# A change to a kernel

A Trainium2 kernel in raw Bass. Each change is traced through the code before it is run; then its result is given, and at the end why.

## The inputs

From the reference program:

~~~python
D_MODEL = 1024
BATCH = 1
SEQ = 256
DEPTH = 2
GRID_W = 64
CTX_LEN = 256
N_MIXERS = 2
EXPAND = 2
E_HY = EXPAND * D_MODEL
FILTER_EMB = 33
FILTER_WIDTH = 64
DECAY_TARGET = 1e-2
FAST_DECAY_PCT = 0.3
SLOW_DECAY_PCT = 1.5
MAX_DECAY = math.log(DECAY_TARGET) / FAST_DECAY_PCT
MIN_DECAY = math.log(DECAY_TARGET) / SLOW_DECAY_PCT
HEAD_DIM = 128
N_HEADS = (EXPAND * D_MODEL) // HEAD_DIM
N_KV = N_HEADS // 4
GROUP = N_HEADS // N_KV
QD = N_HEADS * HEAD_DIM
KVD = N_KV * HEAD_DIM
ROPE_AXIS_DIM = HEAD_DIM // 2
ROPE_THETA = 10000.0
Q_BLOCK = 128
EPS = 1e-6
W_LRU = D_MODEL // 2
LRU_BLOCKS = 8
LRU_C = 8.0
CONV_K = 4
SSM_HEAD_DIM = 64
SSM_D_INNER = D_MODEL
SSM_HEADS = SSM_D_INNER // SSM_HEAD_DIM
SSM_GROUPS = 2
SSM_STATE = 128
SSM_CHUNK = 128
SSM_CONV_CH = SSM_D_INNER + 2 * SSM_GROUPS * SSM_STATE
ATTN_HEAD_DIM = 64
ATTN_Q_HEADS = (D_MODEL // 2) // ATTN_HEAD_DIM
ATTN_KV_HEADS = 2
WINDOW = 128
ATTN_BLOCK = WINDOW
IN_COLS = sum(_SEG)
PEER_HEADS = 8
def setup_inputs(seed=0):
    out = dict(first_inputs(seed))
    for name, value in second_inputs(seed + 1).items():
        if name != "x":
            out[name + "_2"] = value
    return out
def setup_inputs(seed=0):
    import zlib
    import numpy as np
    out = dict(_drawn_inputs(seed))
    spreads = {}
    factors = {'hy_conv_b': 3.066,
     'hy_fb1': 6.618,
     'hy_fb2': 5.535,
     'hy_fb3': 4.985,
     'hy_freq': 4.307,
     'at_q_g': 7.492,
     'at_k_g': 8.0,
     'rg_conv_b_2': 3.534,
     'rg_ba_2': 64.0,
     'rg_bx_2': 47.316,
     'ssm_conv_b_2': 4.157,
     'ssm_d_2': 6.722,
     'ssm_norm_g_2': 5.216,
     'attn_sinks_2': 8.0}
    for name, (base, spread) in spreads.items():
        noise = np.random.default_rng([zlib.crc32(name.encode()), seed]).standard_normal(out[name].shape)
        drawn = base * np.exp(spread * noise) if base else spread * noise
        out[name] = __import__('jax').numpy.asarray(drawn.astype(out[name].dtype))
    for name, factor in factors.items():
        out[name] = (out[name] * factor).astype(out[name].dtype)
    return out
~~~

## The kernel

This version passes the check below. Parts that the changes do not touch are left out, as marked.

~~~python
from contextlib import ExitStack
import numpy as np
import concourse.bass as bass
from concourse import mybir
ALU = mybir.AluOpType
ACT = mybir.ActivationFunctionType
AX_X = mybir.AxisListType.X
F32 = mybir.dt.float32
F32R = mybir.dt.float32r
U32 = mybir.dt.uint32
P = 128
D = 1024
T = 256
T2 = 2 * T
KT = D // P
DEPTH = 2
CHUNK = 2048
UNITS = 4
UNIT = CHUNK // UNITS
RING = 4
E_HY = 2 * D
ADA_EARLY, ADA_LATE = 8, 16
CT = E_HY // P
HEADS, KV_HEADS = 16, 4
# ... lines 25 to 34 left out
CONST = [("ident", P), ("ones", P), ("iota", P), ("causal", P), ("eps6", 1), ("eps5", 1), ("sel", 2)]
HYC = [("re", 2 * T), ("im", 2 * T), ("sn", 2 * T), ("rex", 2 * P), ("ire", 2 * T), ("iim", 2 * T),
       ("z", T)]
ROPE = [("cos", T), ("sin", T), ("rot", P)]
# ... lines 39 to 44 left out
def columns(table):
    at, out = 0, {}
    for name, n in table:
        out[name] = (at, n)
        at += n
    return out, at
class Uses:
    def __init__(self, n):
        self.n, self.base = n, 0
    def at(self, off, i=0, per=0):
        k = self.base + off
        return k % self.n, (k // self.n + i * (per // self.n) if per else k // self.n)
def program(nc, A, out):
    ctx = ExitStack()
    with ctx:
# ... lines 60 to 65 left out
        def table(name, layout):
            at, n = columns(layout)
            t = sb(name, [P, n])
            return t, {k: t[:, a:a + m] for k, (a, m) in at.items()}
# ... lines 70 to 77 left out
        ident, ones, iota = C["ident"], C["ones"], C["iota"]
        RES, VEC = 2 * KT * T, columns(VEC1)[1]
        ARENA = 38160
# ... lines 81 to 84 left out
        arena = nc.alloc_sbuf_tensor_at("arena", [P, ARENA], F32, offset=base + 4 * RES)
        def arena_r(name, at, words):
            return nc.alloc_sbuf_tensor_at(name, [P, words], F32R, offset=base + 4 * (RES + at))
        vec_t = arena[:, ARENA - VEC:]
        V1 = {k: vec_t[:, a:a + m] for k, (a, m) in columns(VEC1)[0].items()}
        class Carve:
            def __init__(self, at=0, mem=arena):
                self.at, self.mem = at, mem
            def take(self, *shape):
                n = int(np.prod(shape))
                ap = self.mem[:, self.at:self.at + n]
                self.at += n
                assert self.at <= ARENA, self.at
# ... lines 98 to 106 left out
        bank = [ctx.enter_context(nc.psum_tensor(f"bank{b}", [P, 512], F32)) for b in range(8)]
        H1_R = view(arena_r("h1_r", 0, 2 * KT * T2)[:, :], 2 * KT)
        H1_HI, H1_LO = H1_R[:, 0:KT, :], H1_R[:, KT:, :]
        c1 = Carve(2 * KT * T2)
        YG_AT = c1.at
# ... lines 112 to 124 left out
        PR4_AT = c1.at
# ... lines 126 to 132 left out
        end1 = c1.at
        ADAROW = arena[:, YG_AT:YG_AT + ADA_EARLY * 256].rearrange("p (n c) -> p n c", n=ADA_EARLY)
        HF = Carve(YG_AT + 2 * 3072).take(4, T)
        keep = BLOCKS * T + 2 * UNITS * UNIT
        KEEP1 = arena[:, keep:keep + P]
        SILC = arena[:, keep + P:keep + 3 * P].rearrange("p (k s) -> p k s", s=32)
        LROW = arena[:, keep + 3 * P:keep + 5 * P]
# ... lines 140 to 142 left out
        SQ1 = arena[:, 0:KT * T2].rearrange("p (k t) -> p k t", k=KT)
# ... lines 144 to 147 left out
        KR = c2.take(KV_HEADS, T2)
        VR = c2.take(KV_HEADS, T2)
        QR = c2.take(HEADS, T)
        ZG = c2.take(HEADS, T)
        SQA = c2.take(512)
        RSA = c2.take(512)
        QN = c2.take(512)
        RT1 = c2.take(512)
        RT2 = c2.take(512)
        QF = c2.take(512)
        VS = c2.take(4, P)
        PRB = c2.take(4, 512)
        PTR = c2.take(4, 512)
        STAT = c2.take(4, 4)
        rope_at, rope_n = columns(ROPE)
# ... lines 163 to 169 stand in the diff
        SQ = c3.take(KT, T)
        MU = c3.take(T)
        RS = c3.take(T)
        PRJ_AT = c3.at
        PRJ = c3.take(34, T)
        MIX_AT = c3.at
        MIX = c3.take(16, T)
        RG_AT = c3.at
# ... lines 178 to 192 left out
        end3 = c3.at
# ... lines 194 to 203 left out
        G = arena[:, 0:BLOCKS * T].rearrange("p (j t) -> p j t", j=BLOCKS)
        c5 = Carve(0, arena_r("peer_r", BLOCKS * T, 2 * UNITS * UNIT + 4 * T))
        SPLIT = c5.take(UNITS, 2, UNIT)
        GPR = c5.take(2, 2, T)
        GA = Carve(BLOCKS * T + c5.at).take(T)
        c5 = Carve(BLOCKS * T)
        OHA = c5.take(8, P)
        OHB = c5.take(8, P)
        PAIR = c5.take(3, T)
# ... lines 213 to 220 left out
        WK_AT = c6.at
# ... lines 222 to 231 left out
        assert c6.at <= MAIN * T, c6.at
# ... lines 233 to 251 left out
        split_lo = sem("split_lo")
        unit_used = sem("unit_used")
        wide_in = sem("wide_in")
        part_hi = sem("part_hi")
        part_lo = sem("part_lo")
        bank_free = sems("bank_free", 2)
# ... lines 258 to 273 left out
        B = [Uses(1), Uses(1)]
        stored = sem("stored")
        def wide(ap, axis, n):
            shape = list(ap.shape)
            shape.insert(axis, n)
# ... lines 279 to 285 stand in the diff
                       (f"peer{l}", MAIN, 1), (f"post{l}", EARLY // 2, 0)]
        first, uses, at, used = {}, {}, 0, [0, 0]
# ... lines 288 to 294 stand in the diff
            full, rest = divmod(n, RING)
            if full > 1:
                with e.Fori(0, full) as i:
                    for j in range(RING):
                        yield i, j
            else:
                for j in range(full * RING):
                    yield 0, j
            for j in range(rest):
                yield full, j
        def slot_of(name, i, j):
# ... lines 306 to 311 stand in the diff
            s, r = slot_of(name, i, j)
            pe.wait_ge(w_landed[s], 16 * (r + 1))
            return wring[:, s, :]
        def wait_done(e, name, i, j):
            s, r = slot_of(name, i, j)
# ... lines 317 to 330 left out
        SPLIT_PHASES = [(name, n) for name, n, _ in PHASES if name != "ada" and name[:3] != "pre"]
        split_first, at = {}, 0
        for name, n in SPLIT_PHASES:
            split_first[name] = at
            at += n * UNITS
        def unit_of(name, i, q):
            return split_first[name] + UNITS * RING * i + q
        def raw_quarter(name, i, j, q):
            return wring[:, slot_of(name, i, j)[0], q * UNIT:(q + 1) * UNIT]
        def hi_quarter(act, name, i, j, q, n, buf):
            s, r = slot_of(name, i, j)
            act.wait_ge(w_landed[s], 16 * (r + 1))
            act.wait_ge(unit_used, n + 1)
            act.activation(SPLIT[:, buf, 0, :], raw_quarter(name, i, j, q), ACT.Copy).then_inc(split_hi, 1)
        def lo_quarter(v, name, i, j, q, n, buf, last):
            v.wait_ge(split_hi, n + 1)
            v.tensor_tensor(SPLIT[:, buf, 1, :], raw_quarter(name, i, j, q), SPLIT[:, buf, 0, :].bitcast(F32),
                            ALU.subtract).then_inc(split_lo, 1)
# ... lines 349 to 358 left out
        def mm3(pe, out_ap, w_hi, w_lo, x_hi, x_lo, start, stop, **kw):
            pe.matmul(out_ap, w_hi, x_hi, start=start, stop=False, **kw)
            pe.matmul(out_ap, w_hi, x_lo, start=False, stop=False, **kw)
            return pe.matmul(out_ap, w_lo, x_hi, start=False, stop=stop, **kw)
        piece = lambda ap, q: ap[:, 4 * q:4 * q + 4, :]
        def parts_scalar(act, src, hi):
            for q in range(UNITS):
                act.activation(piece(hi, q), piece(src, q), ACT.Copy).then_inc(part_hi, 1)
        def parts_vector(v, src, hi, lo, base):
# ... lines 368 to 388 stand in the diff
                work(0, 0)
            if full > 1:
                with e.Fori(0, full - 1) as i:
                    for j in range(RING):
                        work(i, j + 1)
                        drain(i, j)
            lead = (full - 1) if full > 1 else 0
            for j in range(n - RING * lead):
                if RING * lead + j + 1 < n:
                    work(lead, j + 1)
                drain(lead, j)
        def hi_chunk(act, name):
            def work(i, j):
                for q in range(UNITS):
                    hi_quarter(act, name, i, j, q, unit_of(name, i, UNITS * j + q), q)
            return work
        def hi_rest(act, name):
            work = hi_chunk(act, name)
            for j in range(1, 8):
                work(0, j)
        def lo_chunk(v, name):
            def work(i, j):
                for q in range(UNITS):
                    lo_quarter(v, name, i, j, q, unit_of(name, i, UNITS * j + q), q, q == UNITS - 1)
            return work
        def wait_product(e, name, i, j):
            e.wait_ge(unit_used, unit_of(name, i, UNITS * j + UNITS - 1) + 1 + UNITS)
        def ada_scalar(act):
            act.wait_ge(vec_in, 16)
            act.wait_ge(silc_ready, 1)
            act.activation(SILC[:, :, 0:2], V1["c"].rearrange("p (k s) -> p k s", s=2), ACT.Silu).then_inc(silc_ready, 1)
        def ada_rows_of(pe, ap, w):
            for k in range(KT):
                q = slice(32 * (k % 4), 32 * (k % 4) + 32)
# ... lines 423 to 428 left out
        def ada_tensor(pe):
# ... lines 430 to 434 left out
            for j in range(ADA_EARLY):
                w = wait_chunk(pe, "ada", j // RING, j % RING)
                b, u = bank_of("ada", j // RING, j % RING)
                pe.wait_ge(bank_free[b], u + 1)
                ada_rows_of(pe, bank[b], lambda k: w[:, k * 256:(k + 1) * 256]).then_inc(
                    chunk_done[slot_of("ada", j // RING, j % RING)[0]], 1)
                if j:
                    turn(j - 1)
            turn(ADA_EARLY - 1)
        def ada_bias(v, ap, src, at, n):
            return v.tensor_tensor(ap.rearrange("p (n s) -> p n s", s=2), src.rearrange("p (n s) -> p n s", s=2),
                                   wide(V1["ada_b"][:, at:at + n], 2, 2), ALU.add)
        def ada_scale(v, l):
            v.scalar_tensor_tensor(adag[:, l], adac[:, l, 8:16], 1.0, wide(V1["norm_g"][:, 8 * l:8 * l + 8], 2, 2),
                                   ALU.add, ALU.mult)
        def ada_vector(v):
            for j in range(ADA_EARLY):
                b, _ = bank_of("ada", j // RING, j % RING)
                wait_done(v, "ada", j // RING, j % RING)
                v.tensor_copy(ADAROW[:, j, :], bank[b][:, 0:256]).then_inc(bank_free[b], 1)
                v.drain().then_inc(ada_rows, 1)
            sums_vector(v, 0)
            v.wait_ge(ada_cols, ADA_EARLY)
            ada_bias(v, KEEP1[:, 0:4 * ADA_EARLY], bank[2][:, 0:4 * ADA_EARLY], 0, 2 * ADA_EARLY)
# ... lines 459 to 471 left out
        def rms_scalar(act, l):
# ... lines 473 to 478 left out
            act.activation(H1_HI[:, :, T:T2], TM1[:, :, T:T2], ACT.Copy).then_inc(h_ready, 1)
# ... lines 480 to 484 left out
        def sums_vector(v, l):
# ... lines 486 to 488 left out
            v.tensor_tensor(TM1, X, wide(RS1, 1, KT), ALU.mult).then_inc(rs_ready, 1)
        def rms_vector(v, l):
# ... lines 491 to 495 left out
            v.tensor_copy(H1_HI[:, :, 0:T], TM1[:, :, 0:T])
            v.drain()
            v.tensor_tensor(H1_LO[:, :, 0:T], TM1[:, :, 0:T], H1_HI[:, :, 0:T].bitcast(F32), ALU.subtract)
            v.wait_ge(h_ready, 2 * l + 1)
            v.tensor_tensor(H1_LO[:, :, T:T2], TM1[:, :, T:T2], H1_HI[:, :, T:T2].bitcast(F32),
# ... lines 501 to 573 left out
        def tile_product3(pe, name, i, j, t, width):
            pe.wait_ge(bank_free[t], uses[name][t] + j + RING * i + 1)
            for q in (2 * t, 2 * t + 1):
                pe.wait_ge(split_lo, unit_of(name, i, UNITS * j + q) + 1)
# ... lines 578 to 582 left out
                mm.then_inc(unit_used, 1)
        def wait_tile(e, name, i, j, t):
            e.wait_ge(unit_used, unit_of(name, i, UNITS * j + 2 * t + 1) + 1 + UNITS)
        def hyena_tensor(pe):
# ... lines 587 to 595 left out
                tile_product3(pe, "hy_in", i, 2 * j, 0, T2)
                tile_product3(pe, "hy_in", i, 2 * j, 1, T2)
            def tail(i, j):
# ... lines 599 to 620 left out
                tile_product3(pe, "hy_in", i, 2 * j + 1, 0, T2)
                pe.wait_ge(ada_rows, ADA_EARLY + c + 1)
# ... lines 623 to 628 left out
                tile_product3(pe, "hy_in", i, 2 * j + 1, 1, T2)
# ... lines 630 to 649 left out
        def hyena_scalar(act):
# ... lines 651 to 656 left out
            with act.Fori(0, CT // 2) as i:
                for j in range(2):
# ... lines 659 to 673 left out
                    wait_tile(act, "hy_in", i, 2 * j + 1, 1)
                    act.wait_ge(yg_done, c + 1)
                    act.activation(ZS1, bank[1][:, :], ACT.Silu).then_inc(bank_free[1], 1)
                    act.drain().then_inc(zs_ready, 1)
                    hi(i, 2 * j + 2, 1)
        def two(ap):
            return ap.rearrange("p (s t) -> p s t", s=2)
        def hyena_vector(v):
# ... lines 682 to 687 left out
            def conv(c, q, src):
                o, s = two(CX[:, q, :]), two(src)
# ... lines 690 to 696 left out
            def lo(i, j, part):
                for q in (2 * part, 2 * part + 1):
                    lo_quarter(v, "hy_in", i, j, q, unit_of("hy_in", i, UNITS * j + q), q, q == UNITS - 1)
            lo(0, 0, 0)
            lo(0, 0, 1)
            def head(i, j):
# ... lines 703 to 711 left out
                wait_tile(v, "hy_in", i, 2 * j, 0)
                conv(c, 0, bank[0][:, :]).then_inc(bank_free[0], 1)
                lo(i, 2 * j + 1, 0)
                wait_tile(v, "hy_in", i, 2 * j, 1)
                conv(c, 1, bank[1][:, :]).then_inc(bank_free[1], 1)
                v.drain()
                v.tensor_tensor(U, CX[:, 0, :], CX[:, 1, :], ALU.mult).then_inc(u_ready, 1)
            def tail(i, j):
                c = 2 * i + j
                lo(i, 2 * j + 1, 1)
                wait_tile(v, "hy_in", i, 2 * j + 1, 0)
                conv(c, 2, bank[0][:, :]).then_inc(bank_free[0], 1)
                lo(i, 2 * j + 2, 0)
                v.wait_ge(ada_cols, ADA_EARLY + c + 1)
                late = KEEP1[:, 4 * ADA_EARLY:96].rearrange("p (c n) -> p c n", c=ADA_LATE)
                bias = V1["ada_b"][:, 2 * ADA_EARLY:48].rearrange("p (c n) -> p c n", c=ADA_LATE)
                v.tensor_tensor(late[:, c, :].rearrange("p (n s) -> p n s", s=2),
                                bank[2][:, 256:260].rearrange("p (n s) -> p n s", s=2), wide(bias[:, c, :], 2, 2),
# ... lines 730 to 738 left out
                v.tensor_tensor(pr[0], ur, wide(KSPEC[:, 0:2, :], 2, 2), ALU.mult)
                v.tensor_tensor(pr[1], ui, wide(KSPEC[:, 3:5, :], 2, 2), ALU.mult)
                v.tensor_tensor(pr[2], ur, wide(KSPEC[:, 3:5, :], 2, 2), ALU.mult)
                v.tensor_tensor(pr[3][:, 0], ui[:, 0], wide(KSPEC[:, 2, :], 1, 2), ALU.mult)
                v.tensor_tensor(pr[3][:, 1], ui[:, 1], wide(KSPEC[:, 1, :], 1, 2), ALU.mult).then_inc(uspec_free, 1)
# ... lines 744 to 759 left out
        def add_gated(v, name, l, seqs):
            def add(i, j):
                n = i * RING + j
                b, _ = bank_of(name, i, j)
# ... lines 764 to 768 left out
                a.then_inc(bank_free[b], 1)
            ahead(v, 8, lo_chunk(v, name), add, started=True)
# ... lines 771 to 780 left out
        qsq, qss, qsd, qn_ready, qrot, qf_ready = (sem(n) for n in ("qsq", "qss", "qsd", "qn_ready", "qrot", "qf_ready"))
# ... lines 782 to 792 left out
        def kv_tensor(pe):
            for i, j in turns(pe, 4):
                tile_product3(pe, "kv", i, j, 0, T2)
                tile_product3(pe, "kv", i, j, 1, T2)
        def kv_scalar(act):
            def drain_head(i, g):
                wait_tile(act, "kv", i, g, 0)
                act.activation(KR[:, g, :], bank[0][:, :], ACT.Copy).then_inc(bank_free[0], 1)
                wait_tile(act, "kv", i, g, 1)
                act.activation(VR[:, g, :], bank[1][:, :], ACT.Copy).then_inc(bank_free[1], 1)
            ahead(act, KV_HEADS, hi_chunk(act, "kv"), drain_head)
            hi_chunk(act, "q")(0, 0)
            act.drain()
            for g in range(KV_HEADS):
                act.activation(PRB[:, g, :], KR[:, g, :], ACT.Square).then_inc(ksq, 1)
        def gather(act, name, dst, func, n, started=False):
            def drain_bank(i, j):
                b, _ = bank_of(name, i, j)
                wait_product(act, name, i, j)
                act.activation(dst[:, i * RING + j, :], bank[b][:, :], func).then_inc(bank_free[b], 1)
            ahead(act, n, hi_chunk(act, name), drain_bank, started)
        pairs = lambda ap: ap.rearrange("p (n a) t -> p n (a t)", a=2)
        def prep_tensor(pe):
            for g in range(KV_HEADS):
                pe.wait_ge(ksq, g + 1)
                pe.matmul(bank[2 + g][:, :], ones, PRB[:, g, :], start=True, stop=True).then_inc(kss, 1)
            for g in range(KV_HEADS):
# ... lines 820 to 824 left out
        def turn_tensor(pe):
            for g in range(KV_HEADS):
                pe.wait_ge(kn_ready, g + 1)
                pe.wait_ge(rope_in, 16)
                pe.matmul(bank[2 + g][:, 0:T], RO["rot"], KR[:, g, 0:T], start=True, stop=True).then_inc(krot, 1)
        def prep_scalar(act):
            for g in range(KV_HEADS):
                act.wait_ge(kss, g + 1)
                act.activation(PTR[:, g, :], bank[2 + g][:, :], ACT.Sqrt, scale=1.0 / P, bias=C["eps6"]).then_inc(ksd, 1)
            for g in range(KV_HEADS):
                act.wait_ge(vt_done, g + 1)
                act.activation(VR[:, g, :], bank[6 + g % 2][:, :], ACT.Copy).then_inc(v_ready, 1)
        def prep_vector(v):
            for name, n in (("kv", KV_HEADS), ("q", 8)):
                work = lo_chunk(v, name)
# ... lines 840 to 854 stand in the diff
                v.tensor_tensor(RT1[:, 0:T], KR[:, g, 0:T], RO["cos"], ALU.mult)
# ... lines 856 to 868 stand in the diff
                pe.wait_ge(qsq, n + 1)
# ... lines 870 to 876 stand in the diff
                pe.wait_ge(k_ready, KV_HEADS)
            def pair(g, pp, more):
                n = 2 * g + pp
                pe.wait_ge(qf_ready, n + 1)
                for q in range(4):
                    pe.matmul(bank[4 + q][:, :], QF[:, q * P:(q + 1) * P], KR[:, g, :],
# ... lines 883 to 888 stand in the diff
                        mm = pe.transpose(bank[4 + q][:, k * P:(k + 1) * P], PRB[:, q, k * P:(k + 1) * P], ident)
                    mm.then_inc(pt_done, 1)
                pe.wait_ge(vs_ready, g + 1)
                pe.wait_ge(og_done, 2 * n + 2)
                for a in range(2):
                    pe.wait_ge(pt_ready, 4 * n + 2 * a + 2)
                    for k in range(4):
                        mm = pe.matmul(bank[2 + a][:, 0:T], VS[:, k, :], PTV[:, a, k, :], start=(k == 0), stop=(k == 3))
                    mm.then_inc(pv_done, 1)
                if more:
                    rotate(n + 1)
            head_pairs(pe, first, pair)
        def heads_scalar(act):
            act.drain().then_inc(q_in, 1)
            qr = pairs(QR)
# ... lines 904 to 911 left out
            def pair(g, pp, more):
                n = 2 * g + pp
                if more:
                    square(n + 1)
                for q in range(4):
                    act.wait_ge(nmax_ready, 4 * n + q + 1)
                    act.activation(PRB[:, q, :], bank[4 + q][:, :], ACT.Exp, scale=SCALE, bias=STAT[:, 1, q:q + 1],
                                   accum_out=STAT[:, 2, q:q + 1]).then_inc(p_exp, 1)
                if pp == 0:
                    act.wait_ge(og_done, 2 * n + 2)
# ... lines 922 to 931 stand in the diff
        def heads_vector(v):
            v.sem_inc(og_done, 2)
            v.wait_ge(rope_in, 16)
            v.wait_ge(q_in, 1)
            def normed(n):
                v.wait_ge(qsd, n + 1)
                v.reciprocal(RSA, RSA)
                v.drain()
                v.scalar_tensor_tensor(QN, pairs(QR)[:, n, :], V1["q_g"], RSA, ALU.mult, ALU.mult).then_inc(qn_ready, 1)
                v.drain()
# ... lines 942 to 948 stand in the diff
                v.drain()
                normed(0)
                rotated(0)
            def pair(g, pp, more):
                n = 2 * g + pp
                for q in range(4):
                    v.wait_ge(s_done, 4 * n + q + 1)
                    v.reduce_max(STAT[:, 0, q:q + 1], bank[4 + q][:, :], AX_X)
                    v.drain()
                    v.tensor_scalar(STAT[:, 1, q:q + 1], STAT[:, 0, q:q + 1], -SCALE, None, ALU.mult).then_inc(nmax_ready, 1)
                for q in range(4):
                    v.wait_ge(p_exp, 4 * n + q + 1)
# ... lines 961 to 966 stand in the diff
                    v.wait_ge(pv_done, 2 * n + a + 1)
                    v.tensor_tensor(OG[:, 2 * n + a, :], bank[2 + a][:, 0:T], ZG[:, 2 * n + a, :],
                                    ALU.mult).then_inc(og_done, 1)
                if more:
                    rotated(n + 1)
            head_pairs(v, first, pair)
# ... lines 973 to 992 left out
        def norm_vector(v, q, src, centred, g, b, dst, parts):
            v.drain().then_inc(ln_in, 1)
            v.wait_ge(ln_mu, q + 1)
            v.tensor_tensor(centred, src, wide(MU, 1, KT), ALU.subtract).then_inc(ln_xc, 1)
# ... lines 997 to 999 left out
            v.tensor_tensor(centred, centred, wide(RS, 1, KT), ALU.mult)
# ... lines 1001 to 1004 left out
            if parts:
                split_activations(v, dst, *parts)
# ... lines 1007 to 1044 left out
        def proj_tensor(pe, l):
# ... lines 1046 to 1050 left out
            product3(pe, f"proj{l}", 17, h_hi, h_lo1, T, KT)
        def proj_scalar(act, l):
            name = f"proj{l}"
            def drain_bank(i, j):
                b, _ = bank_of(name, i, j)
                wait_product(act, name, i, j)
                act.activation(PRJ2[:, i * RING + j, :], bank[b][:, :], ACT.Copy).then_inc(bank_free[b], 1)
            ahead(act, 17, hi_chunk(act, name), drain_bank)
# ... lines 1059 to 1107 left out
        def lru_scalar(act, l):
# ... lines 1109 to 1122 left out
            act.activation(PRJ[:, Z0:Z0 + 8, :], PRJ[:, Z0:Z0 + 8, :], ACT.Silu)
# ... lines 1124 to 1126 left out
        def lru_vector(v, l):
            L = LV[l]
            name = f"proj{l}"
            work = lo_chunk(v, name)
# ... lines 1131 to 1134 left out
            for t in range(4):
                work(2, t)
                b, u = bank_of(name, 0, t // 2)
                v.wait_ge(bank_free[b], u + 2)
# ... lines 1139 to 1242 left out
        def ssm_scalar(act, l):
            with act.Fori(0, SSM_GROUPS) as g:
                n = 2 * l + g
                for q in range(2):
                    act.wait_ge(bc_conv, 2 * n + q + 1)
                    act.activation(BC[:, q, :], BC[:, q, :], ACT.Silu).then_inc(bc_ready, 1)
                for t in range(-1, 4):
                    if t < 3:
                        m, par = 4 * n + t + 1, (t + 1) % 2
                        act.wait_ge(x_conv, m + 1)
                        act.activation(XS[:, par, :], CV, ACT.Silu).then_inc(x_ready, 1)
# ... lines 1254 to 1265 left out
        def ssm_vector(v, l):
# ... lines 1267 to 1273 left out
            with v.Fori(0, SSM_GROUPS) as g:
# ... lines 1275 to 1282 left out
                def decayed(t):
# ... lines 1284 to 1287 left out
                    v.tensor_tensor(EX1[:, par], EX1[:, par], wide(BC[:, 1, P:2 * P], 1, 2), ALU.mult).then_inc(m_ready, 1)
# ... lines 1289 to 1378 left out
        def window_vector(v, l):
# ... lines 1380 to 1394 left out
            for m0 in range(4):
                m, sm, st = 4 * l + m0, SM[m0 % 2], ST[m0 % 2]
                for hh in range(2):
# ... lines 1398 to 1403 left out
                    v.tensor_tensor(view(sm[:, hh, :], 2), view(sm[:, hh, :], 2), wide(st[:, 4, c], 2, T),
# ... lines 1405 to 1410 left out
        def residual_vector(v, l):
            def add(i, j):
                n = i * RING + j
                b, _ = bank_of(f"out{l}", i, j)
                wait_product(v, f"out{l}", i, j)
                v.scalar_tensor_tensor(tmp[:, n, :], h[:, n, :], ALPHA, bank[b][:, 0:T], ALU.mult,
                                       ALU.add).then_inc(bank_free[b], 1)
            ahead(v, 8, lo_chunk(v, f"out{l}"), add, started=True)
# ... lines 1419 to 1429 left out
        pair = PAIR.rearrange("p q (n t) -> p q n t", t=8).unsqueeze(4)
        def peer_units(e, name, unit, begin=None, middle=None):
            def step(i, j, more):
                n = UNITS * j + 2
                if more:
                    unit(i, j + 1, 0, unit_of(name, i, n), 2)
                if middle:
                    middle(i, j)
                if more:
                    unit(i, j + 1, 1, unit_of(name, i, n + 1), 3)
                    n += 2
                unit(i, j, 2, unit_of(name, i, n), n % UNITS)
                unit(i, j, 3, unit_of(name, i, n + 1), (n + 1) % UNITS)
            for q in range(2):
                unit(0, 0, q, unit_of(name, 0, q), q)
            if begin:
                begin()
            with e.Fori(0, MAIN // RING - 1) as i:
# ... lines 1448 to 1451 left out
        def peer_tensor(pe, l):
            name = f"peer{l}"
            product3(pe, f"wq{l}", 4, h_hi, h_lo2, T, KT)
# ... lines 1455 to 1463 left out
            for i, j in turns(pe, EARLY // 2):
                w = wait_chunk(pe, f"pre{l}", i, j)
                b, u = bank_of(f"pre{l}", i, j)
                pe.wait_ge(bank_free[b], u + 1)
# ... lines 1468 to 1477 left out
            with pe.Fori(0, GROUPS // 4) as i:
                for b in range(4):
# ... lines 1480 to 1483 left out
                    for s in range(4):
                        t = 4 * (b % 2) + s
                        mm = pe.matmul(bank[4 + b][:, s * P:(s + 1) * P], OHA[:, t, :], OHB[:, t, :], start=True, stop=True)
                    mm.then_inc(g_done, 1)
            def tensor_unit(i, j, q, n, buf):
                if q == 0:
                    b, use = bank_of(name, i, j)
                    pe.wait_ge(bank_free[b], use + 1)
# ... lines 1492 to 1495 left out
                pe.wait_ge(split_lo, n + 1)
                for m in range(4):
                    w = slice(m * P, (m + 1) * P)
                    w_hi, w_lo = SPLIT[:, buf, 0, w], SPLIT[:, buf, 1, w]
                    if q < 2:
                        k = 4 * q + m
                        mm = mm3(pe, bank[bank_of(name, i, j)[0]][:, 0:T], w_hi, w_lo, h_hi[:, k, :], h_lo2[:, k, :],
                                 k == 0, k == KT - 1)
                    else:
                        d = 4 * (q - 2) + m
                        mm = mm3(pe, bank[4 + d // 2][:, (d % 2) * T:(d % 2 + 1) * T], w_hi, w_lo, GPR[:, j % 2, 0, :],
                                 GPR[:, j % 2, 1, :], False, True, skip_group_check=True)
                mm.then_inc(unit_used, 1)
            peer_units(pe, name, tensor_unit)
            name = f"post{l}"
            for i, j in turns(pe, EARLY // 2):
                for q in range(UNITS):
# ... lines 1513 to 1515 left out
                    pe.wait_ge(split_lo, unit_of(name, i, UNITS * j + q) + 1)
                    for m in range(4):
                        w, d = slice(m * P, (m + 1) * P), m0 + m
                        mm = mm3(pe, bank[4 + d // 2][:, (d % 2) * T:(d % 2 + 1) * T], SPLIT[:, q, 0, w],
                                 SPLIT[:, q, 1, w], GPR[:, par, 0, :], GPR[:, par, 1, :], False, True,
                                 skip_group_check=True)
                    mm.then_inc(unit_used, 1)
        def peer_scalar(act, l):
            name = f"peer{l}"
            def drain_q(i, j):
                b, _ = bank_of(f"wq{l}", i, j)
                wait_product(act, f"wq{l}", i, j)
                act.activation(pairs(Q8)[:, j, :], bank[b][:, :], ACT.Copy).then_inc(bank_free[b], 1)
            ahead(act, 4, hi_chunk(act, f"wq{l}"), drain_q)
# ... lines 1530 to 1533 left out
            if l + 1 < DEPTH:
                act.dma_start(wide_t[:], A["wide"][l + 1]).then_inc(wide_in, 16)
            def early(i, j):
                b, _ = bank_of(f"pre{l}", i, j)
                wait_done(act, f"pre{l}", i, j)
                act.activation(pairs(G)[:, MAIN // 2 + RING * i + j, :], bank[b][:, :], ACT.Gelu).then_inc(bank_free[b], 1)
            last = EARLY // 2 // RING - 1
            with act.Fori(0, last) as i:
# ... lines 1542 to 1552 left out
            with act.Fori(0, GROUPS // 4) as i:
# ... lines 1554 to 1557 left out
            def gelu(i, j):
                b, _ = bank_of(name, i, j)
                act.wait_ge(unit_used, unit_of(name, i, UNITS * j) + UNITS)
                act.wait_ge(gp_ready, BLOCKS * l + RING * i + j + 2)
                act.activation(GA, bank[b][:, 0:T], ACT.Gelu).then_inc(bank_free[b], 1)
            peer_units(act, name, lambda *a: hi_quarter(act, name, *a),
                       begin=lambda: act.wait_ge(unit_used, unit_of(name, 0, 2) + UNITS), middle=gelu)
            for i, j in turns(act, EARLY // 2):
                hi_chunk(act, f"post{l}")(i, j)
        def peer_pool(pool, l):
            pool.wait_ge(pair_ready, l + 1)
# ... lines 1569 to 1575 stand in the diff
        def top16(v, width):
            for a in range(TOP):
                v.max(V16[:, a, 0:8], WK[:, a, 0, 0:width])
            v.drain()
            for a in range(TOP):
                v.max_index(I16[:, a, 0:8], V16[:, a, 0:8], WK[:, a, 0, 0:width])
                v.match_replace(WK[:, a, 1, 0:width], V16[:, a, 0:8], WK[:, a, 0, 0:width], -3.0e38)
            v.drain()
            for a in range(TOP):
                v.max(V16[:, a, 8:16], WK[:, a, 1, 0:width])
            v.drain()
            for a in range(TOP):
                v.max_index(I16[:, a, 8:16], V16[:, a, 8:16], WK[:, a, 1, 0:width])
            v.drain()
        def peer_vector(v, l):
            name = f"peer{l}"
            by_turn = lambda ap: ap.rearrange("p (n a) k -> p n a k", a=TOP)
            work = lo_chunk(v, f"wq{l}")
            for j in range(4):
                work(0, j)
            v.wait_ge(sc_in, 8 * (l + 1))
            with v.Fori(0, 2 * ROWS // TOP) as i:
# ... lines 1598 to 1604 left out
            with v.Fori(0, NR // TOP) as i:
                for a in range(TOP):
                    v.tensor_tensor(view(WK[:, a, 0, :], TOPK), wide(tv4[:, i, a, 0, :], 2, TOPK),
                                    wide(tv4[:, i, a, 1, :], 1, TOPK), ALU.add)
# ... lines 1609 to 1614 left out
            v.tensor_tensor(g0, BV, wide(BV[:, :, 0], 2, TOPK), ALU.subtract).then_inc(gate_in, 1)
# ... lines 1616 to 1623 left out
            for m in range(2):
                v.drain()
                v.tensor_tensor(eq, wide(PAF[:, m, :], 2, TOPK), wide(iota[:, 0:TOPK], 1, NR * TOPK), ALU.is_equal)
                v.drain()
                v.tensor_tensor(EQ2.rearrange("p n (k a) -> p n k a", a=TOPK), EQ.rearrange("p n (k a) -> p n k a", a=TOPK),
                                wide(tif[:, :, m, :], 2, TOPK), ALU.mult)
# ... lines 1630 to 1636 left out
            v.tensor_tensor(g0, g0, wide(MXS[:, 1, :], 2, TOPK), ALU.mult)
            v.drain().then_inc(ijg_ready, 1)
            v.wait_ge(pair_ready, l + 1)
            v.drain()
            def gated(b, x):
                v.wait_ge(g_in, GROUPS * l + x + 5)
# ... lines 1643 to 1648 stand in the diff
                                        pair[:, 0, 2 * i + b // 2, t, :], ALU.is_equal, ALU.mult)
                a.then_inc(hot, 1)
            hots(0, 0)
            hots(0, 1)
            with v.Fori(0, GROUPS // 4 - 1) as i:
# ... lines 1654 to 1666 left out
            def gate(i, j):
                b, use = bank_of(name, i, j)
                v.wait_ge(bank_free[b], use + 2)
                v.wait_ge(unit_used, unit_of(name, i, UNITS * j - 2) + UNITS)
# ... lines 1671 to 1678 left out
            def kept(i, j, par):
                v.wait_ge(unit_used, unit_of(name, i, UNITS * j + 2 * par) - 2 + UNITS)
# ... lines 1681 to 1684 left out
            for i, j in turns(v, EARLY // 2):
                for q in range(UNITS):
                    if q % 2 == 0:
                        kept(i, j, q // 2)
                    lo_quarter(v, name, i, j, q, unit_of(name, i, UNITS * j + q), q, q == UNITS - 1)
            v.wait_ge(unit_used, unit_of(name, 0, UNITS * EARLY // 2) + UNITS)
            for b in range(4):
                v.scalar_tensor_tensor(pairs(tmp)[:, b, :], pairs(h_hi)[:, b, :].bitcast(F32), ALPHA, bank[4 + b][:, :],
                                       ALU.mult, ALU.add)
            v.drain()
            for b in range(4):
                v.scalar_tensor_tensor(pairs(tmp)[:, b, :], pairs(h_lo2)[:, b, :].bitcast(F32), ALPHA,
                                       pairs(tmp)[:, b, :], ALU.mult, ALU.add)
        block = ctx.enter_context(nc.Block())
        @block.sync
        def _(sp):
            sp.dma_start(vec_t, A["vec"]).then_inc(vec_in, 16)
            for j in range(2):
                stream_chunk(sp, "ada", A["w_ada"], 0, j, j)
            sp.dma_start(const_t[:], A["const"]).then_inc(tables_in, 16)
            sp.dma_start(hyc_t, A["hyc"]).then_inc(tables_in, 16)
            for j in range(2, RING):
                stream_chunk(sp, "ada", A["w_ada"], 0, j, j)
            sp.dma_start(X, A["xin"]).then_inc(x_in, 16)
            for j in range(RING, ADA_EARLY):
                stream_chunk(sp, "ada", A["w_ada"], j // RING, j % RING, j)
# ... lines 1711 to 1713 left out
            sp.dma_start(wide_t[:], A["wide"][0]).then_inc(wide_in, 16)
            stream(sp, "hy_out", A["w_hyout"], 8)
            stream(sp, "kv", A["w_kv"], 4)
# ... lines 1717 to 1719 left out
            for l in range(DEPTH):
# ... lines 1721 to 1723 left out
                two = A[f"w_peer{l}"].rearrange("(n a) p c -> n p a c", a=2)
                stream_pairs(sp, f"pre{l}", two[:, :, :, 0:KT * P])
                stream(sp, f"peer{l}", A[f"w_peer{l}"], MAIN)
                stream_pairs(sp, f"post{l}", two[:, :, :, KT * P:])
# ... lines 1728 to 1731 left out
        def _(pool):
            with pool.Fori(0, ADA_LATE) as c:
                pool.wait_ge(late_done, c + 1)
                pool.dma_start(LATE, A["w_ada"][ADA_EARLY + c]).then_inc(late_landed, 16)
# ... lines 1736 to 1740 left out
        def _(act):
# ... lines 1742 to 1747 left out
            parts_scalar(act, YG, YG_HI)
            hi_rest(act, "hy_out")
            sums_scalar(act, 1)
            rms_scalar(act, 1)
            kv_scalar(act)
# ... lines 1753 to 1759 stand in the diff
            parts_scalar(act, OG, OG_HI)
            hi_rest(act, "at_out")
            act.wait_ge(wide_in, 48)
            norm_scalar(act, 0, PRJ[:, 0:8, :])
            for l in range(DEPTH):
# ... lines 1765 to 1769 left out
                hi_chunk(act, f"out{l}")(0, 0)
# ... lines 1771 to 1777 left out
        def _(v):
# ... lines 1779 to 1783 left out
            add_gated(v, "hy_out", 0, 2)
# ... lines 1785 to 1788 left out
            lo_chunk(v, "at_out")(0, 0)
            parts_vector(v, OG, OG_HI, OG_LO, UNITS)
# ... lines 1791 to 1796 left out
            for l in range(DEPTH):
# ... lines 1798 to 1801 left out
                lo_chunk(v, f"out{l}")(0, 0)
                parts_vector(v, MIX, MIX_HI, MIX_LO, (2 + l) * UNITS)
# ... lines 1804 to 1809 left out
        def _(pe):
            for s in chunk_done:
                pe.sem_inc(s, 1)
            for s in bank_free:
                pe.sem_inc(s, 1)
            pe.sem_inc(unit_used, UNITS)
# ... lines 1816 to 1819 left out
            pe.wait_ge(h_ready, 2)
            hyena_tensor(pe)
            product3(pe, "hy_out", 8, YG_HI, YG_LO, T2, 16, parts=0)
            sums_tensor(pe, 1)
            pe.wait_ge(h_ready, 4)
# ... lines 1825 to 1831 stand in the diff
            norm_tensor(pe, 0, X)
            pe.sem_inc(rg_act, 2)
            pe.sem_inc(g_done, 2)
            pe.sem_inc(g_in, 4)
            for l in range(DEPTH):
# ... lines 1837 to 1841 left out
                product3(pe, f"out{l}", 8, MIX_HI, MIX_LO, T, 16, parts=(2 + l) * UNITS)
# ... lines 1843 to 1845 left out
def tiles(w, order, kt):
    k, n = w.shape
    t = w.reshape(kt, P, n // P, P).transpose(2, 1, 0, 3)[list(order)].reshape(len(order), P, kt * P)
    per = CHUNK // (kt * P)
    return np.ascontiguousarray(t.reshape(-1, per, P, kt * P).transpose(0, 2, 1, 3).reshape(-1, P, CHUNK))
# ... lines 1851 to 1855 left out
def constants():
# ... lines 1857 to 1868 left out
    re, sn = np.cos(ang), -np.sin(ang)
# ... lines 1870 to 1875 left out
    iim = -np.sin(ang).T * (2.0 / T2)
# ... lines 1877 to 1882 left out
    z = np.concatenate([lin, np.cos(arg), -np.sin(arg)], 1).astype(f).T
# ... lines 1884 to 1893 left out
    rot = np.zeros((P, P))
    for base in (0, 64):
        for c in range(32):
            rot[base + c + 32, base + c] = -1
            rot[base + c, base + c + 32] = 1
    rope = np.concatenate([np.cos(angle.astype(f)).T, np.sin(angle.astype(f)).T, rot], 1).astype(f)
    return const, amask.reshape(P, -1), hyc, np.ascontiguousarray(d.astype(f)), rope
def layout(a):
# ... lines 1902 to 1917 left out
    lay, wide = [], []
    for l in range(DEPTH):
# ... lines 1920 to 1934 left out
        wide.append(np.concatenate([
# ... lines 1936 to 1939 left out
    at = a["at_w_in"][0]
    arrays = {
        "const": const, "vec": vec, "lay": np.stack(lay), "wide": np.stack(wide), "hyc": hyc, "decay": decay, "rope": rope, "w4": w4, "xin": x,
        "w_ada": a["ada_w"].reshape(2, KT, P, 12, 256).transpose(0, 3, 2, 1, 4).reshape(24, P, CHUNK),
        "w_hy": tiles(a["hy_w_in"][0], hy, KT), "w_hyout": tiles(a["hy_w_out"][0], range(8), 16),
        "w_kv": tiles(at, [t for g in range(4) for t in (16 + g, 20 + g)], KT),
        "w_q": tiles(at, range(16), KT), "w_z": tiles(at, range(24, 40), KT),
# ... lines 1947 to 1972 left out
~~~

## The check

Each version is built for the chip and then run in the instruction-level simulator with its race detector on. The run must end, and the outputs must be finite and agree with the reference within bounds. A version can fail by a data race, a semaphore race, a deadlock, NaN or inf, wrong values, a read of memory that it has not written, or a refusal by the build. The simulator fills memory that was never written with NaN and refuses most reads of bytes that still belong to an earlier tile.

## Change 1, to the kernel above

~~~diff
--- before.py
+++ after.py
@@ -163,7 +163,7 @@
         rope_t = c2.take(rope_n)
         RO = {k: rope_t[:, a:a + m] for k, (a, m) in rope_at.items()}
         assert max(c2.at, end1) <= BLOCKS * T, (c2.at, end1)
-        OG = arena[:, 0:HEADS * T].rearrange("p (h t) -> p h t", h=HEADS)
+        OG = ZG
         og_r = H1_R.rearrange("p a t -> p (a t)")
         OG_LO, OG_HI = view(og_r[:, 0:HEADS * T], HEADS), view(og_r[:, HEADS * T:2 * HEADS * T], HEADS)
         c3 = Carve()
@@ -279,7 +279,7 @@
             return ap.unsqueeze(axis).to_broadcast(shape)
         def col(ap, c):
             return ap.unsqueeze(2)[:, c, :]
-        PHASES = [("ada", ADA_EARLY, 1), ("hy_in", 32, 2), ("hy_out", 8, 1), ("kv", 4, 2), ("q", 8, 1), ("z", 8, 1),
+        PHASES = [("ada", ADA_EARLY, 1), ("hy_in", 32, 2), ("hy_out", 8, 1), ("kv", 4, 2), ("q", 8, 1), ("z", 8, 3),
                   ("at_out", 8, 1)]
         for l in range(DEPTH):
             PHASES += [(f"proj{l}", 17, 1), (f"out{l}", 8, 1), (f"wq{l}", 4, 1), (f"pre{l}", EARLY // 2, 1),
@@ -288,7 +288,7 @@
         for name, n, banks in PHASES:
             first[name], uses[name] = at, list(used)
             for k in range(n):
-                for b in {0: (), 1: ((at + k) % 2,), 2: (0, 1)}[banks]:
+                for b in {0: (), 1: ((at + k) % 2,), 2: (0, 1), 3: (1,)}[banks]:
                     used[b] += 1
             at += n
         def turns(e, n):
@@ -306,6 +306,8 @@
             k = first[name] + j
             return k % RING, k // RING + i
         def bank_of(name, i, j):
+            if name == "z":
+                return 1, uses[name][1] + RING * i + j
             b = (first[name] + j) % 2
             return b, uses[name][b] + j // 2 + (RING // 2) * i
         def wait_chunk(pe, name, i, j):
@@ -368,21 +370,23 @@
             for q in range(UNITS):
                 v.wait_ge(part_hi, base + q + 1)
                 v.tensor_tensor(piece(lo, q), piece(src, q), piece(hi, q).bitcast(F32), ALU.subtract).then_inc(part_lo, 1)
+        def chunk3(pe, name, i, j, x_hi, x_lo, width, kt, parts=None):
+            b, u = bank_of(name, i, j)
+            pe.wait_ge(bank_free[b], u + 1)
+            for q in range(UNITS):
+                c = unit_of(name, i, UNITS * j + q)
+                pe.wait_ge(split_lo, c + 1)
+                if parts is not None:
+                    pe.wait_ge(part_lo, parts + q + 1)
+                for m in range(UNIT // P):
+                    t, k = divmod(q * (UNIT // P) + m, kt)
+                    w = slice(m * P, (m + 1) * P)
+                    mm = mm3(pe, bank[b][:, t * width:(t + 1) * width], SPLIT[:, q, 0, w], SPLIT[:, q, 1, w],
+                             x_hi[:, k, :], x_lo[:, k, :], k == 0, k == kt - 1)
+                mm.then_inc(unit_used, 1)
         def product3(pe, name, n, x_hi, x_lo, width, kt, parts=None):
             for i, j in turns(pe, n):
-                b, u = bank_of(name, i, j)
-                pe.wait_ge(bank_free[b], u + 1)
-                for q in range(UNITS):
-                    c = unit_of(name, i, UNITS * j + q)
-                    pe.wait_ge(split_lo, c + 1)
-                    if parts is not None:
-                        pe.wait_ge(part_lo, parts + q + 1)
-                    for m in range(UNIT // P):
-                        t, k = divmod(q * (UNIT // P) + m, kt)
-                        w = slice(m * P, (m + 1) * P)
-                        mm = mm3(pe, bank[b][:, t * width:(t + 1) * width], SPLIT[:, q, 0, w], SPLIT[:, q, 1, w],
-                                 x_hi[:, k, :], x_lo[:, k, :], k == 0, k == kt - 1)
-                    mm.then_inc(unit_used, 1)
+                chunk3(pe, name, i, j, x_hi, x_lo, width, kt, parts)
         def ahead(e, n, work, drain, started=False):
             full, rest = divmod(n, RING)
             if not started:
@@ -840,15 +844,14 @@
                 for i, j in turns(v, n):
                     work(i, j)
             work = lo_chunk(v, "z")
+            work(0, 0)
             for g in range(KV_HEADS):
-                work(0, g)
                 v.wait_ge(ksd, g + 1)
                 v.reciprocal(PTR[:, g, :], PTR[:, g, :])
                 v.drain()
                 v.scalar_tensor_tensor(KR[:, g, :], KR[:, g, :], V1["k_g"], PTR[:, g, :],
                                        ALU.mult, ALU.mult).then_inc(kn_ready, 1)
-            for j in range(KV_HEADS, 8):
-                work(0, j)
+            work(0, 1)
             for g in range(KV_HEADS):
                 v.drain()
                 v.wait_ge(krot, g + 1)
@@ -856,13 +859,16 @@
                 v.tensor_tensor(RT2[:, 0:T], bank[2 + g][:, 0:T], RO["sin"], ALU.mult)
                 v.drain()
                 v.tensor_tensor(KR[:, g, 0:T], RT1[:, 0:T], RT2[:, 0:T], ALU.add).then_inc(k_ready, 1)
+            work(0, 2)
         def head_pairs(e, first, pair):
             first()
-            with e.Fori(0, KV_HEADS - 1) as g:
-                for pp in range(2):
-                    pair(g, pp, True)
-            for pp in range(2):
-                pair(KV_HEADS - 1, pp, pp == 0)
+            for n in range(2 * KV_HEADS):
+                pair(n // 2, n % 2, n < 2 * KV_HEADS - 1)
+        Z_HI, Z_LO = H1_HI[:, :, 0:T], H1_LO[:, :, 0:T]
+        def z_out(act, j):
+            b, _ = bank_of("z", 0, j)
+            wait_product(act, "z", 0, j)
+            act.activation(pairs(ZG)[:, j, :], bank[b][:, :], ACT.Silu).then_inc(bank_free[b], 1)
         def heads_tensor(pe):
             pe.wait_ge(q_in, 1)
             def squares(n):
@@ -870,7 +876,7 @@
                 pe.matmul(bank[0][:, :], ones, SQA, start=True, stop=True).then_inc(qss, 1)
             def rotate(n):
                 pe.wait_ge(qn_ready, n + 1)
-                pe.matmul(bank[1][:, :], RO["rot"], QN, start=True, stop=True).then_inc(qrot, 1)
+                pe.matmul(bank[0][:, :], RO["rot"], QN, start=True, stop=True).then_inc(qrot, 1)
             def first():
                 squares(0)
                 rotate(0)
@@ -883,6 +889,8 @@
                               start=True, stop=True).then_inc(s_done, 1)
                 if more:
                     squares(n + 1)
+                if n + 2 < 8:
+                    chunk3(pe, "z", 0, n + 2, Z_HI, Z_LO, T, KT)
                 for q in range(4):
                     pe.wait_ge(p_ready, 4 * n + q + 1)
                     for k in range(4):
@@ -922,10 +930,14 @@
                     act.activation(VS, view2(VR[:, g, :], 4), ACT.Copy).then_inc(vs_ready, 1)
                 if more:
                     root(n + 1)
+                if n + 3 < 8:
+                    hi_chunk(act, "z")(0, n + 3)
                 for q in range(4):
                     act.wait_ge(pt_done, 4 * n + q + 1)
                     act.activation(PTV[:, q // 2, :, (q % 2) * P:(q % 2 + 1) * P], view2(bank[4 + q][:, :], 4),
                                    ACT.Copy).then_inc(pt_ready, 1)
+                if n + 2 < 8:
+                    z_out(act, n + 2)
             head_pairs(act, first, pair)
         def view2(ap, a):
             return ap.rearrange("p (a b) -> p a b", a=a)
@@ -942,7 +954,7 @@
                 v.tensor_tensor(two(RT1), two(QN), wide(RO["cos"], 1, 2), ALU.mult)
             def rotated(n):
                 v.wait_ge(qrot, n + 1)
-                v.tensor_tensor(two(RT2), two(bank[1][:, :]), wide(RO["sin"], 1, 2), ALU.mult)
+                v.tensor_tensor(two(RT2), two(bank[0][:, :]), wide(RO["sin"], 1, 2), ALU.mult)
                 v.drain()
                 v.tensor_tensor(QF, RT1, RT2, ALU.add).then_inc(qf_ready, 1)
             def first():
@@ -961,6 +973,8 @@
                     v.reciprocal(STAT[:, 3, q:q + 1], STAT[:, 2, q:q + 1])
                     v.drain()
                     v.tensor_scalar(PRB[:, q, :], PRB[:, q, :], STAT[:, 3, q:q + 1], None, ALU.mult).then_inc(p_ready, 1)
+                if n + 3 < 8:
+                    lo_chunk(v, "z")(0, n + 3)
                 if more:
                     normed(n + 1)
                 for a in range(2):
@@ -1569,7 +1583,7 @@
             for i in range(GROUPS // 2):
                 for half in range(2):
                     pool.wait_ge(g_done, GROUPS * l + 2 * i + half + 1)
-                    for s in range(4):
+                    for s in range(1, 4):
                         a = pool.tensor_scalar(OHB[:, 4 * half + s, :], iota, pair[:, 2, i, 4 * half + s, :], None,
                                                ALU.is_equal)
                     a.then_inc(hot_b, 1)
@@ -1643,6 +1657,8 @@
                 v.tensor_tensor(G4[:, x, :, MAIN:], view(bank[4 + b][:, :], 4)[:, :, MAIN:], G4[:, x, :, MAIN:], ALU.mult)
             def hots(i, b):
                 v.wait_ge(g_done, GROUPS * l + 4 * i + b + 1)
+                t = 4 * (b % 2)
+                v.tensor_scalar(OHB[:, t, :], iota, pair[:, 2, 2 * i + b // 2, t, :], None, ALU.is_equal)
                 for s in range(4):
                     t = 4 * (b % 2) + s
                     a = v.tensor_scalar(OHA[:, t, :], iota, pair[:, 1, 2 * i + b // 2, t, :],
@@ -1753,7 +1769,10 @@
             gather(act, "q", pairs(QR), ACT.Copy, 8, started=True)
             hi_chunk(act, "z")(0, 0)
             prep_scalar(act)
-            gather(act, "z", pairs(ZG), ACT.Silu, 8, started=True)
+            hi_chunk(act, "z")(0, 1)
+            z_out(act, 0)
+            hi_chunk(act, "z")(0, 2)
+            z_out(act, 1)
             heads_scalar(act)
             hi_chunk(act, "at_out")(0, 0)
             act.wait_ge(og_done, HEADS + 2)
@@ -1825,7 +1844,8 @@
             kv_tensor(pe)
             product3(pe, "q", 8, H1_HI[:, :, 0:T], H1_LO[:, :, 0:T], T, KT)
             prep_tensor(pe)
-            product3(pe, "z", 8, H1_HI[:, :, 0:T], H1_LO[:, :, 0:T], T, KT)
+            for j in range(2):
+                chunk3(pe, "z", 0, j, Z_HI, Z_LO, T, KT)
             turn_tensor(pe)
             heads_tensor(pe)
             product3(pe, "at_out", 8, OG_HI, OG_LO, T, 16, parts=UNITS)
~~~

### Trace

1. The hunks in order.
 - H1: `OG = ZG`; the gated output moves from arena words 0–4095 onto the z buffer.
 - H2, H3: "z" gets bank code 3, meaning bank 1 only.
 - H4: `bank_of("z")` returns bank 1 with use `uses + RING*i + j`.
 - H5: the `product3` body becomes `chunk3`.
 - H6: `prep_vector` keeps lo units of z chunks 0, 1, 2 only. `head_pairs` is unrolled. `Z_HI`, `Z_LO`, `z_out` are new.
 - H7, H8: rotate moves from bank 1 to bank 0; PE gets z chunk n+2 in pair n.
 - H9: ACT gets hi of z n+3 and `z_out(n+2)`.
 - H10, H11: DVE `rotated` reads bank 0; lo of z n+3 is added.
 - H12, H13: Pool builds OHB for s = 1..3 and DVE builds tile `4*(b%2)`.
 - H14, H15: ACT and PE main sequences run z 0 and 1 before the heads.

2. H1: does the in-place product lose data? `v.tensor_tensor(OG[:, 2*n+a, :], bank[2+a][:, 0:T], ZG[:, 2*n+a, :], mult)` reads and writes the same elements at the same addresses, one PSUM input and one SBUF input. There is no shifted overlap, and the shape is [P,16,256] as before. Head h of ZG is read once, in its own pair.

3. H1: why the old place could not stay, and whether the new one survives. H1_R is 8192 words at arena 0, so the old OG lay on H1_HI, which z now reads during the heads. OG_LO and OG_HI still lie on H1_HI and H1_LO. First write there: `parts_scalar(act, OG, OG_HI)` after `act.wait_ge(og_done, HEADS + 2)`, 18, meaning all eight pairs are gated. The last z chunk (7) runs on PE in pair 5, and ACT has itself waited for it in `z_out(7)`. `parts_vector` writes OG_LO after `part_hi`, so it is later still. OG in ZG must then live until `parts_vector` ends. The printed c3 writes, such as `norm_scalar(0, PRJ)`, come after the at_out product. Table DMAs in the left-out lines cannot be seen, and are not guessed at.

4. H2–H4: bank counts. For z, `used[1]` rises by 8 and `used[0]` by 0. `bank_of("z",0,j)` gives use U+j for j = 0..7, with U = `uses["z"][1]`. PE waits U+j+1, which holds when U+j earlier releases plus the initial one have happened; `z_out(j)` gives the next. For at_out, use on bank 1 begins at U+8, and bank 0 keeps its q count. Later phases take their base from `uses`, so they shift consistently. `slot_of("z",0,7)` gives (first+7)%4 and (first+7)//4, valid with i = 0; `unit_of("z",0,4j+q)` is first+4j+q. Counts agree.

5. Coverage of chunks. PE: 0, 1, then n+2 for n = 0..5, so 2..7. ACT hi: 0, 1, 2, then n+3 for n = 0..4, so 3..7. DVE lo: 0, 1, 2, then 3..7. `z_out`: 0, 1, then 2..7. Each is complete, in order, and followed by at_out unit 0. The semaphores `split_hi`, `split_lo` and `unit_used` therefore stay consecutive.

6. Can the prefix block? ACT: hi z0, prep_scalar, hi z1, out 0, hi z2, out 1. DVE: lo z0, the kn loop, lo z1, rotations, lo z2. PE: prep, z0, z1, turn.
 - hi z1 needs `unit_used` of z0; PE z0 needs lo z0, which DVE issues before `ksd`.
 - The kn loop needs `ksd` from prep_scalar, which needs only `kss` from PE prep.
 - lo z1 needs hi z1, which needs z0: done.
 - PE z1 needs lo z1 and out 0; out 0 follows hi z1 on ACT.
 - turn follows z1 and needs `kn_ready`, set before lo z1.
 - lo z2 needs hi z2, which needs z1.
No cycle.

7. Pair 0 by hand. PE: scores, squares(1), z2 (lo z2 precedes heads_vector; bank 1 freed by out 1), then transposes on `p_ready`. ACT: square(1), exps, VS, root(1), hi z3 (needs z2 used, which PE issues before any `p_ready` wait), then the PT copies, then out 2. DVE: maxima, `p_ready`, lo z3 (needs hi z3), normed(1), gating, rotated(1). All four `p_ready` increments come before DVE can stall in lo z3, so PE is free.
 Pair 4: z6 needs lo z6 from pair 3 and out 5 from pair 3; hi z7 needs z6. Pair 5: z7, no hi, out 7. Pairs 6 and 7 add nothing.
 ACT's `pt_done` waits depend on PE transposes after the z chunk, whose inputs are already complete. No cycle here either.

8. Is ZG ready when DVE reads it? out n+2 ends ACT's pair n; the read in pair n+2 waits `pv_done`, which waits `pt_ready` of pair n+2, incremented by later ACT instructions. The Trainium skill's PSUM page gives ScalarE a strict FIFO queue and fires engine-attached increments on completion. For pairs 0 and 1, `act.drain().then_inc(q_in, 1)` closes it.

9. H7, H10: bank 0 now takes both squares and rotate. squares(n+1) writes it; root(n+1) reads it on ACT and gives `qsd`; `normed` waits `qsd` and gives `qn_ready`; rotate waits `qn_ready`, so the write follows the ACT read. DVE `rotated` reads, drains, adds and gives `qf_ready`; squares(n+2) comes after `pe.wait_ge(qf_ready, n + 2)` at the head of pair n+1. After pair 7, at_out on bank 0 is behind `qf_ready` 8. First use: `q_in` follows q's drained gather. The Trainium skill's PSUM page makes simultaneous access to one bank by two engines an error, and these handshakes exclude it. Bank 1 belongs to z alone, with PE and ACT alternating through `unit_used` and `bank_free`.

10. Banks 4–7 in pair 0: krot banks 2..5 are read by DVE before `k_ready` 4, and PE waits that in `first`; VR's banks 6, 7 are read by ACT before `q_in`. Moving turn after z1 only delays it.

11. H6 unroll: n = 0..7 gives (g, pp) = (0,0)..(3,1), with `more` false only at 7, as before. `Z_HI` slices are the same operands the old product used. `z_out` reads PSUM and writes fp32 SBUF, legal on ScalarE; pair j covers heads 2j and 2j+1.

12. H12, H13: Pool's group 2i'+half with i' = 2i+b//2, half = b%2 equals 4i+b, so DVE's `g_done` wait is the same threshold and `pair[:, 2, 2*i + b//2, t, :]` is the same column, t = 0 or 4. Pool still writes t = 1..3 and 5..7 and still increments `hot_b`. DVE's OHB write precedes the last OHA write that increments `hot`, on one in-order engine. DVE has passed `v.wait_ge(pair_ready, l + 1)`, the wait Pool uses. iota and the [P,1] column are both SBUF from partition 0. PE's `hot` wait is in left-out lines, but OHA already depends on it, and it now covers tile t.

13. Weighing: no fault is found. The riskiest new access is DVE's read of ZG head 2(n+2) written inside pair n, closed by `pe.wait_ge(pt_ready, 4 * n + 2 * a + 2)` before `pv_done`. What remains is an unseen DMA that might reuse ZG's words early. The forecast is a pass.

Verdict before the run: it passes the check (chance of passing: 85 in 100).

### Result

The version passed the check. It also gave the right result on a Trainium2 chip.

## Why change 1 passed

A near version read memory that it had not written, or went out of bounds:

~~~text
RuntimeError: Attempt to read data for sbuf tensor h1_r_52 (id: 15) accessed memory that's potentially conflicting with
  - arena_51 (line 85, 
~~~

From that version to this one:

~~~diff
--- before.py
+++ after.py
@@ -164,5 +164,5 @@
         RO = {k: rope_t[:, a:a + m] for k, (a, m) in rope_at.items()}
         assert max(c2.at, end1) <= BLOCKS * T, (c2.at, end1)
-        OG = arena[:, 0:HEADS * T].rearrange("p (h t) -> p h t", h=HEADS)
+        OG = ZG
         og_r = H1_R.rearrange("p a t -> p (a t)")
         OG_LO, OG_HI = view(og_r[:, 0:HEADS * T], HEADS), view(og_r[:, HEADS * T:2 * HEADS * T], HEADS)
~~~

The easiest place to break is the storage of `OG`. z chunks 2 to 7 now run inside pairs 0 to 5, so `H1_HI` and `H1_LO` must stay intact until pair 5. `H1_R` covers arena words 0–8191, with `H1_HI` in words 0–4095, exactly where the old `OG` lay.

In the near version, pair 0 gates heads 0 and 1 into words 0–511, which is `H1_HI[:, 0, :]`. PE then issues z chunk 3 in pair 1, after `pe.wait_ge(qf_ready, n + 1)`; the matching `rotated(1)` follows that gating on DVE. The product thus reads overwritten input. The message names `h1_r_52` read against `arena_51`; the instructions are likely z chunk 3 and that gating.

`OG = ZG` removes the overlap. Each element is read and written in place once, and `z_out(n + 2)` precedes the `pt_ready` increments of pair n+2 that lead to `pv_done`. The next write over the z input, `parts_scalar`, follows `og_done` 18, after chunk 7. The starting kernel could use the old place because `product3(pe, "z", ...)` preceded `heads_tensor` and ACT drained z before `q_in`.

The deciding rule, that an input keeps its bytes until its last reader, comes from the code's layout; the message shows its breach.

The trace in hindsight. The forecast was right. Step 3 decided it: the old `OG` lay on `H1_HI`, which z still reads during the heads, and `og_done` 18 puts the split writes after chunk 7. Step 8 closes the write-to-read order in `ZG`.

Step 6 is right that `ksd` needs only `kss`, but it leaves out that `prep_scalar` also has `act.wait_ge(vt_done, g + 1)` before hi z1. The lines of `prep_tensor` that likely supply it are left out.

Step 10 is wrong that moving turn after z1 "only delays it": before the change `turn_tensor(pe)` followed all eight z chunks, so now it runs earlier, after two. This does no harm, because turn waits `kn_ready`, which follows `ksd`, ACT's read of the same banks.

Step 3's remark on later c3 writes and step 12's `hot` wait on PE rest on left-out lines. The pass settles the doubt about early reuse of `ZG` for this run, on the simulator and on the chip.

To carry over. When a product is moved later to overlap another phase, find every buffer carved from the same words as its inputs and check that each write there comes after the moved product's last read.
